# A change to a kernel

A Trainium2 kernel in Tile. Each change is traced through the code before it is run; then its result is given, and at the end why.

## The inputs

From the reference program:

~~~python
D_MODEL = 1024
BATCH = 1
SEQ = 1024
DEPTH = 2
MIX_WIDTH = D_MODEL
A_WIDTH = MIX_WIDTH // 2
B_WIDTH = MIX_WIDTH - A_WIDTH
A_HEADS = 4
A_V_HEAD = A_WIDTH // A_HEADS
A_QK_HEAD = A_V_HEAD // 2
B_HEAD = 64
B_Q_HEADS = B_WIDTH // B_HEAD
B_KV_HEADS = 2
B_REP = B_Q_HEADS // B_KV_HEADS
GRID_W = 64
ROPE_THETA = 10000.0
NUM_BUCKETS = 32
MAX_DISTANCE = 128
Q_BLOCK = 128
EPS = 1e-6
SPLIT_SIZES = [A_WIDTH, A_WIDTH, A_WIDTH, A_WIDTH,
               B_WIDTH, B_KV_HEADS * B_HEAD, B_KV_HEADS * B_HEAD, B_WIDTH]
IN_COLS = sum(SPLIT_SIZES)
SPLIT_POINTS = [int(v) for v in np.cumsum(SPLIT_SIZES)[:-1]]
kernel_name = "hymba_diffattn_gqa_axialrope_encoder"
_drawn_inputs = setup_inputs
def setup_inputs(seed: int = 0) -> dict:
    key = jax.random.key(seed)
    ks = jax.random.split(key, 10)
    f32 = jnp.float32
    x = jax.random.normal(ks[0], (BATCH, SEQ, D_MODEL), f32)
    rel_bias = 0.5 * jax.random.normal(ks[1], (NUM_BUCKETS, A_HEADS), f32)
    pre_norm_g = 1.0 + 0.05 * jax.random.normal(ks[2], (DEPTH, D_MODEL), f32)
    w_in = jax.random.normal(ks[3], (DEPTH, D_MODEL, IN_COLS), f32) * D_MODEL ** -0.5
    diff_lambda = 0.1 * jax.random.normal(ks[4], (DEPTH, 4, A_QK_HEAD), f32)
    diff_subln_g = 1.0 + 0.05 * jax.random.normal(ks[5], (DEPTH, A_V_HEAD), f32)
    q_norm_g = 1.0 + 0.05 * jax.random.normal(ks[6], (DEPTH, B_HEAD), f32)
    k_norm_g = 1.0 + 0.05 * jax.random.normal(ks[7], (DEPTH, B_HEAD), f32)
    w_out = jax.random.normal(ks[8], (DEPTH, MIX_WIDTH, D_MODEL), f32) * MIX_WIDTH ** -0.5
    post_norm_g = 1.0 + 0.05 * jax.random.normal(ks[9], (DEPTH, D_MODEL), f32)
    return {"x": x, "rel_bias": rel_bias, "pre_norm_g": pre_norm_g, "w_in": w_in,
            "diff_lambda": diff_lambda, "diff_subln_g": diff_subln_g,
            "q_norm_g": q_norm_g, "k_norm_g": k_norm_g, "w_out": w_out,
            "post_norm_g": post_norm_g}
def setup_inputs(seed=0):
    import zlib
    import numpy as np
    out = dict(_drawn_inputs(seed))
    spreads = {}
    factors = {'q_norm_g': 8.0, 'k_norm_g': 8.0}
    for name, (base, spread) in spreads.items():
        noise = np.random.default_rng([zlib.crc32(name.encode()), seed]).standard_normal(out[name].shape)
        drawn = base * np.exp(spread * noise) if base else spread * noise
        out[name] = __import__('jax').numpy.asarray(drawn.astype(out[name].dtype))
    for name, factor in factors.items():
        out[name] = (out[name] * factor).astype(out[name].dtype)
    return out
~~~

## The kernel

This version passes the check below. Parts that the changes do not touch are left out, as marked.

~~~python
import math
from contextlib import ExitStack
import concourse.bass as bass
import concourse.tile as tile
from concourse import mybir
from concourse.masks import make_identity
from concourse._compat import with_exitstack
F32 = mybir.dt.float32
F32R = mybir.dt.float32r
AF = mybir.ActivationFunctionType
ALU = mybir.AluOpType
AX = mybir.AxisListType
PSUM = bass.MemoryType.PSUM
DRAM = bass.MemoryType.DRAM
P = 128
S = 1024
D = 1024
NT = 8
# ... lines 19 to 26 stand in the diff
C_AQ, C_AK, C_AV, C_AG, C_BQ, C_BK, C_BG = 0, 512, 1024, 1536, 2048, 2560, 2816
@with_exitstack
# ... lines 29 to 34 stand in the diff
    sb = pool("sb", bufs=1)
    sm = pool("sm", bufs=1)
    ps = pool("ps", bufs=1, space=PSUM)
    dr = pool("dr", bufs=1, space=DRAM)
    uid = [0]
    def nm(p):
        uid[0] += 1
        return f"{p}{uid[0]}"
    def h_tile(shape, dt=F32):
        return sb.tile(shape, dt, tag="h", name=nm("h"), bufs=10)
    def w_tile(shape, dt=F32R):
        return sb.tile(shape, dt, tag="w", name=nm("w"), bufs=8)
    def e_tile(shape=(P, 1024), dt=F32):
        return sb.tile(list(shape), dt, tag="e", name=nm("e"), bufs=6)
    def y_tile(shape=(P, D), dt=F32):
        return sb.tile(list(shape), dt, tag="y", name=nm("y"), bufs=8)
    def o_tile(shape=(P, 512)):
        return sb.tile(list(shape), F32, tag="o", name=nm("o"), bufs=2)
    def s_tile(n=1, tag="s", bufs=12):
        return sm.tile([P, n], F32, tag=f"{tag}{n}", name=nm("s"), bufs=bufs)
    def ps_s(shape=(P, 1024), dt=F32):
        return ps.tile(list(shape), dt, tag="S", name=nm("pS"), bufs=2)
    def ps_t(shape=(P, 512), dt=F32):
        return ps.tile(list(shape), dt, tag="T", name=nm("pT"), bufs=2)
    def ps_o():
        return ps.tile([P, 512], F32, tag="O", name=nm("pO"), bufs=2)
    def d_tile(shape, name):
        return dr.tile(shape, F32, tag=name, name=name)
    def f(t):
        return t.bitcast(F32)
    def bcast_row(row, n):
        return row.broadcast_to([P, n])
# ... lines 67 to 99 stand in the diff
        per = 2048 // n
        for k0 in range(0, NK, per):
            raw = h_tile([P, per, n])
            hi = w_tile([P, per, n])
            lo = w_tile([P, per, n])
            step = per // 2
            for q in range(2):
                r0 = (k0 + q * step) * P
# ... lines 108 to 122 stand in the diff
            a, b = k // 4, k % 4
            mm3(dst, h[0][a][:, b, c0:c0 + P], h[1][a][:, b, c0:c0 + P], w[0][k], w[1][k], k)
    def mm_col(dst, h, w, cb):
        cs = slice(cb * P, cb * P + P)
        for k in range(NK):
            a, b = k // 4, k % 4
            mm3(dst, w[0][k][:, cs], w[1][k][:, cs], h[0][a][:, b, :], h[1][a][:, b, :], k)
    rep_d = d_tile([4, P, 2048], "rep_d")
    def build_bias_rows():
        rbT = s_tile(4, "rbT", 1)
        nc.sync.dma_start(rbT[:32], rel_bias)
        line_d = d_tile([4, 2048], "line_d")
        for j in range(2):
            oh = e_tile()
            nc.sync.dma_start(oh[:32], onehot[:, j * 1024:j * 1024 + 1024])
# ... lines 138 to 146 stand in the diff
    def prep(l):
        lam_init = 0.8 - 0.6 * math.exp(-0.3 * l)
        gsub = cst.tile([P, P], F32, tag="gsub", name=f"gsub{l}")
        neglam = cst.tile([P, 1], F32, tag="neglam", name=f"neglam{l}")
        tabs = h_tile([P, 4, NT, 64])
        dl = o_tile((P, 4, 64))
        nc.sync.dma_start(dl, diff_lambda[l:l + 1].broadcast_to([P, 4, 64]))
# ... lines 154 to 166 stand in the diff
            g = cst.tile([P, 64], F32, tag="ng", name=nm("ng"))
            gs = cst.tile([P, 64], F32, tag="ngs", name=nm("ngs"))
# ... lines 169 to 178 stand in the diff
    def first_weights(l):
        return load_w(w_in[l], C_BK, 256), load_w(w_in[l], C_BQ)
    def layer(l, hT, w_kv, w_q, tabs, gsub, neglam):
        last = l == DEPTH - 1
        lam_init = 0.8 - 0.6 * math.exp(-0.3 * l)
        wl = w_in[l]
        aq_d = d_tile([4, 64, 4, 1024], f"aq_d{l}")
        ak_d = d_tile([4, 2, P, S], f"ak_d{l}")
        av_d = d_tile([4, P, 2, NT, P], f"av_d{l}")
        bq_d = d_tile([4, P, 4, 512], f"bq_d{l}")
        bk_d = d_tile([P, 2, 2, S], f"bk_d{l}")
        bv_d = d_tile([P, 2, NT, P], f"bv_d{l}")
        ys = [None] * NT
        def gate_post(t, gi, src):
# ... lines 193 to 219 stand in the diff
            kk = e_tile((P, 2, 64))
# ... lines 221 to 229 stand in the diff
            def later():
# ... lines 231 to 255 stand in the diff
                                      f(sq_).rearrange("p (h j) c -> p h j c", j=2)[:, :, j, :])
            return later
        def av_post(t, src):
            sv = e_tile((P, 2, 512), F32R)
            split(sv[:, 0, :], sv[:, 1, :], src)
            for hl in range(2):
                nc.sync.dma_start(av_d[:, :, hl, t, :].rearrange("h p c -> p h c"),
                                  f(sv)[:, hl, :].rearrange("p (h c) -> p h c", c=P))
        queue = []
        def tok_chunk(w, post, n=512, tiles=range(NT), delay=2):
            for j, t in enumerate(tiles):
                pt = ps_o() if j % 2 else ps_s((P, 512))
                mm_tok(pt[:, :n], hT, t, w)
                while len(queue) >= delay:
                    queue.pop(0)()
                more = post(t, pt[:, :n])
                if more:
                    queue.append(more)
        def col_chunk(w, scale, store):
            for cb in range(4):
                pt = ps_s()
                for th in range(2):
                    mm_col(pt[:, th * 512:th * 512 + 512], hT[th], w, cb)
                    if queue and (cb or th):
# ... lines 280 to 287 stand in the diff
            for i in range(2):
                for c in range(2):
                    nc.sync.dma_start(dst[:, :, 2 * i + c, :],
                                      parts[i][c * 64:c * 64 + 64].rearrange("d (t k) -> d t k", k=P))
        def store_k(h, parts):
            for i in range(2):
                nc.sync.dma_start(ak_d[h, i], parts[i])
        lo4, hi4 = range(4), range(4, 8)
        tok_chunk(w_kv, bkv_post, 256, lo4, KD)
        tok_chunk(w_q, bq_post, 512, lo4, QD)
        tok_chunk(w_kv, bkv_post, 256, hi4, KD)
# ... lines 299 to 349 stand in the diff
            q = h_tile([P, 1536], F32R)
            for half in range(2):
                nc.sync.dma_start(f(q)[half * 64:half * 64 + 64, :1024], aq_d[h, :, g, :])
            nc.sync.dma_start(f(q)[:, 1024:], bq_d[h, :, g, :])
            return q
        def load_ak(h):
            K = h_tile([P, 2, S], F32R)
            for i in range(2):
                nc.sync.dma_start(f(K)[i * 64:i * 64 + 64], ak_d[h, i].rearrange("(c p) t -> p c t", p=64))
            T5 = h_tile([P, 1920])
            rows_h = rep_d[h]
            nc.sync.dma_start(T5, bass.AP(tensor=rows_h.tensor, offset=rows_h.offset + 127,
                                          ap=[[2047, P], [1, 1920]]))
            return K, T5
        def load_av(h):
            V = h_tile([P, 2, NT, P], F32R)
            nc.sync.dma_start(f(V), av_d[h])
            return V
        def load_bk(kv):
# ... lines 369 to 508 stand in the diff
            g_pre = e_tile()
            nc.sync.dma_start(g_pre, bcast_row(pre_norm_g[l + 1:l + 2, :], D))
        def mm_out(dst, yT, w):
            for k in range(NK):
                mm3(dst, yT[0][:, k, :], yT[1][:, k, :], w[0][k], w[1][k], k)
        def y_transposed(t):
            if t == NT - 1:
                yT = [e_tile((P, NK, P), F32R) for _ in range(2)]
            else:
                both = h_tile([P, 2, NK, P], F32R)
                yT = [both[:, i] for i in range(2)]
            for kh in range(2):
# ... lines 521 to 527 stand in the diff
        yTs = [y_transposed(0)]
        yn = [None] * NT
        ss = [[None] * NT for _ in range(2)]
        def out_half(nh, t, pY):
            if nh == 0:
# ... lines 533 to 549 stand in the diff
                nc.sync.dma_start(x1_d[rows, :], yn[t])
                prenorm_a(yn[t], g_pre, yn[t], xt)
        w = load_w(w_out[l], 0)
        for t in range(NT):
            pY = ps_o()
            mm_out(pY, yTs[t], w)
            if t + 1 < NT:
                yTs.append(y_transposed(t + 1))
            out_half(0, t, pY)
        w = load_w(w_out[l], 512)
        nxt = None
        if not last:
            nxt = (*first_weights(l + 1), *prep(l + 1))
        hN = []
        for t in range(NT):
            pY = ps_o()
            mm_out(pY, yTs[t], w)
            out_half(1, t, pY)
            finish(t)
            if not last:
                if t in (3, 6):
                    hN.append(new_h(t // 4))
                for u in {3: range(4), 6: (4, 5, 6), 7: (7,)}.get(t, ()):
                    prenorm_b(u, yn[u], hN[-1])
        return hN, nxt
    hT = [new_h(0), new_h(1)]
    given = None
    for t in range(NT):
        xt = y_tile()
        nc.sync.dma_start(xt, x[0, t * P:(t + 1) * P, :])
        if t == 0:
            g0 = e_tile()
            nc.sync.dma_start(g0, bcast_row(pre_norm_g[0:1, :], D))
        if t == 1:
            first = first_weights(0)
        if t == 4:
            given = (*first, *prep(0))
            build_bias_rows()
        ht = e_tile()
        prenorm_a(xt, g0, ht, ht)
        prenorm_b(t, ht, hT[t // 4])
    for l in range(DEPTH):
        hT, given = layer(l, hT, *given)
def _constants():
    import numpy as np
    rel = np.arange(2047) - 1023
    n = np.abs(rel)
    large = 8 + (np.log(np.maximum(n, 1).astype(np.float32) / np.float32(8))
                 / np.float32(math.log(16)) * np.float32(8)).astype(np.int32)
    bucket = np.where(rel > 0, 16, 0) + np.where(n < 8, n, np.minimum(large, 15))
    onehot = np.zeros((32, 2048), np.float32)
    onehot[bucket, np.arange(2047)] = 1.0
    inv = np.float32(10000.0) ** (-np.arange(0, 32, 2, dtype=np.float32) / np.float32(32))
    tok = np.arange(S)
    ang = np.concatenate([(tok // 64).astype(np.float32)[:, None] * inv,
                          (tok % 64).astype(np.float32)[:, None] * inv], axis=1)
    cos, sin = np.cos(ang), np.sin(ang)
    c2 = np.repeat(cos, 2, axis=1)
    s2 = np.stack([-sin, sin], axis=-1).reshape(S, 64)
    rope = np.stack([c2, s2]).reshape(2, NT, P, 64).transpose(2, 0, 1, 3)
    return onehot, np.ascontiguousarray(rope.astype(np.float32))
_INS = ['x', 'rel_bias', 'pre_norm_g', 'w_in', 'diff_lambda', 'diff_subln_g', 'q_norm_g', 'k_norm_g',
        'w_out', 'post_norm_g']
_OUTS = [((1, 1024, 1024), 'float32')]
def kernel(**inputs):
# ... lines 615 to 617 left out
    from concourse import mybir as _mybir
    from concourse.bass_utils import run_bass_kernel_spmd as _run
# ... lines 620 to 624 left out
    arrays, args = {}, []
    for name, a in named.items():
        arrays[f"in_{name}_dram"] = a
        args.append(nc.dram_tensor(f"in_{name}_dram", a.shape, _mybir.dt.from_np(a.dtype), kind="ExternalInput").ap())
    for i, (shape, dtype) in enumerate(_OUTS):
        dt = _mybir.dt.from_np(_np.dtype(dtype))
        args.append(nc.dram_tensor(f"out_{i}_dram", shape, dt, kind="ExternalOutput").ap())
    with _tile.TileContext(nc) as tc:
        hybrid_encoder(tc, *args)
    r = _run(nc, [arrays], core_ids=[0])
    got = tuple(r.results[0][f"out_{i}_dram"] for i in range(len(_OUTS)))
    return got[0]
~~~

## The check

Each version is built for the chip and then run in the instruction-level simulator with its race detector on. The run must end, and the outputs must be finite and agree with the reference within bounds. A version can fail by a data race, a semaphore race, a deadlock, NaN or inf, wrong values, a read of memory that it has not written, or a refusal by the build. The simulator fills memory that was never written with NaN and refuses most reads of bytes that still belong to an earlier tile. Tile gives a tile its slot at its first write; tiles of one tag take their slots in the order in which the code first writes them, while other ready work may be reordered; a deadlock over slots is found when the kernel is built. The race detector takes semaphore waits and drains, with what follows from them, as order. Queue order serves between TensorE's matmuls and transposes, except in the row-tile case below; on another engine it does not order a compute instruction's write after an earlier compute instruction's read, whatever the distance. It also counts as data races, when nothing orders them, two engines on one PSUM bank and 32-partition quadrant, reads included; two matmuls from different row tiles of one tiling mode into one bank and quadrant; and two Pool instructions in which different Q7 cores both read or both write the same 16 partitions, the cores being counted from each operand's start partition. A wait on an engine's compute instruction covers its earlier compute instructions. Most reads of SBUF or PSUM bytes last written under another tensor's name are refused, padding included.

## Change 1, to the kernel above

~~~diff
--- before.py
+++ after.py
@@ -19,8 +19,10 @@
 NK = 8
 DEPTH = 2
 EPS = 1e-6
-TD = 3
-PH = ()
+AD = 3
+BD = 2
+CD = 1
+PH = None
 YD = 2
 QD = 3
 KD = 3
@@ -29,6 +31,19 @@
 def hybrid_encoder(ctx, tc, x, rel_bias, pre_norm_g, w_in, diff_lambda, diff_subln_g,
                    q_norm_g, k_norm_g, w_out, post_norm_g, onehot, rope, out):
     nc = tc.nc
+    inorder = []
+    class Engine:
+        def __init__(self, eng):
+            self.eng = eng
+        def __getattr__(self, name):
+            fn = getattr(self.eng, name)
+            def call(*args, **kw):
+                ins = fn(*args, **kw)
+                if self.eng in inorder:
+                    tc.keep_in_program_order(ins)
+                return ins
+            return call
+    pe, dve, act, gps = Engine(nc.tensor), Engine(nc.vector), Engine(nc.scalar), Engine(nc.gpsimd)
     def pool(name, **kw):
         return ctx.enter_context(tc.tile_pool(name=name, **kw))
     cst = pool("cst", bufs=1)
@@ -67,33 +82,33 @@
     ident_w = e_tile((P, P))
     make_identity(nc, ident_w)
     identr = cst.tile([P, P], F32R, tag="identr", name="identr")
-    nc.vector.tensor_copy(identr, ident_w)
+    dve.tensor_copy(identr, ident_w)
     ident = f(identr)
     mhalf = cst.tile([P, 16], F32, tag="mhalf", name="mhalf")
-    nc.gpsimd.memset(mhalf, -0.5)
+    gps.memset(mhalf, -0.5)
     x1_d = d_tile([S, D], "x1_d")
     def rpow(dst, src, scale, eps):
         n = src.shape[-1]
-        nc.vector.tensor_scalar(dst, src, scale, eps, ALU.mult, ALU.add)
-        nc.gpsimd.tensor_tensor(dst, dst, mhalf[:, :n], ALU.pow)
+        dve.tensor_scalar(dst, src, scale, eps, ALU.mult, ALU.add)
+        gps.tensor_tensor(dst, dst, mhalf[:, :n], ALU.pow)
     def split(hi, lo, src):
-        nc.scalar.copy(hi, src)
-        nc.vector.tensor_tensor(lo, src, f(hi), ALU.subtract)
+        act.copy(hi, src)
+        dve.tensor_tensor(lo, src, f(hi), ALU.subtract)
     def new_h(th):
         return [[h_tile([P, 4, 512], F32R) for _ in range(2)] for _ in range(2)]
     def prenorm_a(xt, g, ht, junk):
         ss = s_tile()
-        nc.scalar.activation(junk, xt, AF.Square, accum_out=ss)
+        act.activation(junk, xt, AF.Square, accum_out=ss)
         rs = s_tile()
         rpow(rs, ss, 1.0 / D, EPS)
-        nc.vector.scalar_tensor_tensor(ht, xt, rs, g, ALU.mult, ALU.mult)
+        dve.scalar_tensor_tensor(ht, xt, rs, g, ALU.mult, ALU.mult)
     def prenorm_b(t, ht, hT):
         c0 = (t % 4) * P
         for kh in range(2):
             pT = ps_t((P, 4, P))
             for i in range(4):
                 k = kh * 4 + i
-                nc.tensor.transpose(pT[:, i, :], ht[:, k * P:(k + 1) * P], ident)
+                pe.transpose(pT[:, i, :], ht[:, k * P:(k + 1) * P], ident)
             split(hT[0][kh][:, :, c0:c0 + P], hT[1][kh][:, :, c0:c0 + P], pT)
     def load_w(src, c0, n=512):
         his, los = [], []
@@ -108,15 +123,15 @@
                 sl = slice(q * step, q * step + step)
                 nc.sync.dma_start(raw[:, sl, :],
                                   src[r0:r0 + step * P, c0:c0 + n].rearrange("(k p) c -> p k c", p=P))
-                nc.scalar.copy(hi[:, sl, :], raw[:, sl, :])
-                nc.gpsimd.tensor_tensor(lo[:, sl, :], raw[:, sl, :], f(hi[:, sl, :]), ALU.subtract)
+                act.copy(hi[:, sl, :], raw[:, sl, :])
+                gps.tensor_tensor(lo[:, sl, :], raw[:, sl, :], f(hi[:, sl, :]), ALU.subtract)
             his += [hi[:, i, :] for i in range(per)]
             los += [lo[:, i, :] for i in range(per)]
         return his, los
     def mm3(dst, xh, xl, wh, wl, k):
-        nc.tensor.matmul(dst, xh, wh, start=(k == 0), stop=False)
-        nc.tensor.matmul(dst, xh, wl, start=False, stop=False)
-        nc.tensor.matmul(dst, xl, wh, start=False, stop=(k == NK - 1))
+        pe.matmul(dst, xh, wh, start=(k == 0), stop=False)
+        pe.matmul(dst, xh, wl, start=False, stop=False)
+        pe.matmul(dst, xl, wh, start=False, stop=(k == NK - 1))
     def mm_tok(dst, hT, t, w):
         h, c0 = hT[t // 4], (t % 4) * P
         for k in range(NK):
@@ -138,9 +153,9 @@
             pl = ps_s()
             for i in range(2):
                 c = i * 512
-                nc.tensor.matmul(pl[:4, c:c + 512], rbT[:32], oh[:32, c:c + 512], start=True, stop=True)
+                pe.matmul(pl[:4, c:c + 512], rbT[:32], oh[:32, c:c + 512], start=True, stop=True)
             lt = e_tile()
-            nc.vector.tensor_scalar(lt[:4], pl[:4], -1.0, None, ALU.mult)
+            dve.tensor_scalar(lt[:4], pl[:4], -1.0, None, ALU.mult)
             nc.sync.dma_start(line_d[:, j * 1024:j * 1024 + 1024], lt[:4])
         for h in range(4):
             nc.sync.dma_start(rep_d[h], line_d[h:h + 1, :].broadcast_to([P, 2048]))
@@ -154,13 +169,13 @@
         lp = s_tile(2, "lp", 1)
         junk = o_tile((P, 64))
         for j in range(2):
-            nc.vector.tensor_tensor(junk, dl[:, 2 * j, :], dl[:, 2 * j + 1, :], ALU.mult)
-            nc.vector.tensor_reduce(out=lp[:, j:j + 1], in_=junk, axis=AX.X, op=ALU.add)
-        nc.scalar.activation(lp, lp, AF.Exp)
-        nc.vector.tensor_tensor(neglam, lp[:, 1:2], lp[:, 0:1], ALU.subtract)
-        nc.vector.tensor_scalar(neglam, neglam, 1.0, -lam_init, ALU.mult, ALU.add)
+            dve.tensor_tensor(junk, dl[:, 2 * j, :], dl[:, 2 * j + 1, :], ALU.mult)
+            dve.tensor_reduce(out=lp[:, j:j + 1], in_=junk, axis=AX.X, op=ALU.add)
+        act.activation(lp, lp, AF.Exp)
+        dve.tensor_tensor(neglam, lp[:, 1:2], lp[:, 0:1], ALU.subtract)
+        dve.tensor_scalar(neglam, neglam, 1.0, -lam_init, ALU.mult, ALU.add)
         nc.sync.dma_start(gsub, bcast_row(diff_subln_g[l:l + 1, :], P))
-        nc.vector.tensor_scalar(gsub, gsub, 1.0 - lam_init, None, ALU.mult)
+        dve.tensor_scalar(gsub, gsub, 1.0 - lam_init, None, ALU.mult)
         cs_t = e_tile((P, 2, NT, 64))
         nc.sync.dma_start(cs_t, rope)
         for j, gsrc in enumerate((q_norm_g, k_norm_g)):
@@ -169,10 +184,10 @@
             nc.sync.dma_start(g, bcast_row(gsrc[l:l + 1, :], 64))
             g2 = g.rearrange("p (i two) -> p i two", two=2)
             gs2 = gs.rearrange("p (i two) -> p i two", two=2)
-            nc.vector.tensor_copy(gs2[:, :, 0:1], g2[:, :, 1:2])
-            nc.vector.tensor_copy(gs2[:, :, 1:2], g2[:, :, 0:1])
+            dve.tensor_copy(gs2[:, :, 0:1], g2[:, :, 1:2])
+            dve.tensor_copy(gs2[:, :, 1:2], g2[:, :, 0:1])
             for i, gg in ((0, g), (1, gs)):
-                nc.vector.tensor_tensor(tabs[:, 2 * j + i], cs_t[:, i],
+                dve.tensor_tensor(tabs[:, 2 * j + i], cs_t[:, i],
                                         gg.rearrange("p (o c) -> p o c", o=1).broadcast_to([P, NT, 64]),
                                         ALU.mult)
         return tabs, gsub, neglam
@@ -193,27 +208,27 @@
             if ys[t] is None:
                 ys[t] = y_tile()
             dst = ys[t][:, gi * 512:gi * 512 + 512]
-            nc.scalar.activation(dst, src, AF.Silu)
+            act.activation(dst, src, AF.Silu)
             if gi == 0:
                 d4 = dst.rearrange("p (h c) -> p h c", c=P)
                 g4 = gsub.rearrange("p (o c) -> p o c", o=1).broadcast_to([P, 4, P])
-                nc.vector.tensor_tensor(d4, d4, g4, ALU.mult)
+                dve.tensor_tensor(d4, d4, g4, ALU.mult)
         def rope_norm(src, t, nh, tab, eps, scale, dst):
             sq = e_tile((P, nh, 64))
-            nc.scalar.activation(sq, src, AF.Square)
+            act.activation(sq, src, AF.Square)
             ms = s_tile(nh, "ms", 3)
-            nc.vector.tensor_reduce(out=ms, in_=sq, axis=AX.X, op=ALU.add)
+            dve.tensor_reduce(out=ms, in_=sq, axis=AX.X, op=ALU.add)
             ta = tabs[:, tab, t:t + 1, :].broadcast_to([P, nh, 64])
             tb = tabs[:, tab + 1, t:t + 1, :].broadcast_to([P, nh, 64])
-            nc.vector.tensor_tensor(dst, src, ta, ALU.mult)
+            dve.tensor_tensor(dst, src, ta, ALU.mult)
             s4 = src.rearrange("p h (i two) -> p h i two", two=2)
             q4 = sq.rearrange("p h (i two) -> p h i two", two=2)
             b4 = tb.rearrange("p h (i two) -> p h i two", two=2)
             for a in range(2):
-                nc.vector.tensor_tensor(q4[:, :, :, a], s4[:, :, :, 1 - a], b4[:, :, :, a], ALU.mult)
-            nc.vector.tensor_tensor(dst, dst, sq, ALU.add)
+                dve.tensor_tensor(q4[:, :, :, a], s4[:, :, :, 1 - a], b4[:, :, :, a], ALU.mult)
+            dve.tensor_tensor(dst, dst, sq, ALU.add)
             rpow(ms, ms, scale, eps)
-            nc.vector.tensor_tensor(dst, dst, ms.rearrange("p (h o) -> p h o", o=1).broadcast_to([P, nh, 64]),
+            dve.tensor_tensor(dst, dst, ms.rearrange("p (h o) -> p h o", o=1).broadcast_to([P, nh, 64]),
                                     ALU.mult)
         def bkv_post(t, src):
             kv = src.rearrange("p (h c) -> p h c", c=64)
@@ -221,9 +236,9 @@
             rope_norm(kv[:, 0:2], t, 2, 2, EPS, 1.0 / 64, kk)
             st = y_tile((P, 2, 2, 2, 64), F32R)
             for dup in range(2):
-                nc.scalar.copy(st[:, :, 0, dup, :], kk)
+                act.copy(st[:, :, 0, dup, :], kk)
             for dup in range(2):
-                nc.vector.tensor_tensor(st[:, :, 1, dup, :], kk, f(st[:, :, 0, 0, :]), ALU.subtract)
+                dve.tensor_tensor(st[:, :, 1, dup, :], kk, f(st[:, :, 0, 0, :]), ALU.subtract)
             sv = e_tile((P, 2, 2, 64), F32R)
             split(sv[:, :, 0, :], sv[:, :, 1, :], kv[:, 2:4])
             nc.sync.dma_start(bv_d[:, :, t, :], f(sv).rearrange("p h a c -> p h (a c)"))
@@ -231,25 +246,25 @@
                 pk = ps_t((P, 4, P), F32R)
                 for hh in range(2):
                     for hl in range(2):
-                        nc.tensor.transpose(pk[:, hh * 2 + hl, :],
+                        pe.transpose(pk[:, hh * 2 + hl, :],
                                             st[:, hh, hl].rearrange("p a c -> p (a c)"), identr)
                 sk = y_tile((P, 4, P), F32R)
-                nc.scalar.copy(sk, f(pk))
+                act.copy(sk, f(pk))
                 nc.sync.dma_start(bk_d[:, :, :, t * P:(t + 1) * P].rearrange("p a b c -> p (a b) c"), f(sk))
             return later
         def bq_post(t, src):
             qq = e_tile((P, 8, 64))
             rope_norm(src.rearrange("p (h c) -> p h c", c=64), t, 8, 0, 64 * EPS, 1.0, qq)
             st = y_tile((P, 8, 2, 64), F32R)
-            nc.scalar.copy(st[:, :, 0, :], qq)
-            nc.gpsimd.tensor_tensor(st[:, :, 1, :], qq, f(st[:, :, 0, :]), ALU.subtract)
+            act.copy(st[:, :, 0, :], qq)
+            gps.tensor_tensor(st[:, :, 1, :], qq, f(st[:, :, 0, :]), ALU.subtract)
             def later():
                 sq_ = y_tile((P, 8, P), F32R)
                 for hh in range(2):
                     pq = ps_t((P, 4, P), F32R)
                     for i in range(4):
-                        nc.tensor.transpose(pq[:, i, :], st[:, hh * 4 + i].rearrange("p a c -> p (a c)"), identr)
-                    nc.scalar.copy(sq_[:, hh * 4:hh * 4 + 4, :], f(pq))
+                        pe.transpose(pq[:, i, :], st[:, hh * 4 + i].rearrange("p a c -> p (a c)"), identr)
+                    act.copy(sq_[:, hh * 4:hh * 4 + 4, :], f(pq))
                 c0 = (t % 2) * P
                 for j in range(2):
                     nc.sync.dma_start(bq_d[:, :, t // 2, j * 256 + c0:j * 256 + c0 + P].rearrange("h p c -> p h c"),
@@ -280,8 +295,8 @@
                         queue.pop(0)()
                 hi = e_tile(dt=F32R)
                 lo = e_tile(dt=F32R)
-                nc.scalar.activation(hi, pt, AF.Copy, scale=scale)
-                nc.vector.scalar_tensor_tensor(lo, pt, scale, f(hi), ALU.mult, ALU.subtract)
+                act.activation(hi, pt, AF.Copy, scale=scale)
+                dve.scalar_tensor_tensor(lo, pt, scale, f(hi), ALU.mult, ALU.subtract)
                 store(cb, (f(hi), f(lo)))
         def store_q(h, parts):
             dst = aq_d[h].rearrange("d g (t x k) -> d (g t) x k", t=2, x=4)
@@ -299,51 +314,195 @@
         tok_chunk(w_q, bq_post, 512, hi4, QD)
         col_chunk(load_w(wl, C_AQ), -0.125, store_q)
         col_chunk(load_w(wl, C_AK), 1.0, store_k)
+        inorder[:] = [nc.tensor]
         tok_chunk(load_w(wl, C_AV), av_post)
         tok_chunk(load_w(wl, C_AG), lambda t, s: gate_post(t, 0, s))
         tok_chunk(load_w(wl, C_BG), lambda t, s: gate_post(t, 1, s))
-        av_parts, trans, late = [], [], []
-        def tick():
-            for i, (n, fn) in enumerate(late):
-                late[i] = (n - 1, fn)
-            while late and late[0][0] <= 0:
-                late.pop(0)[1]()
-        def step(unit, out=None):
-            more = unit()
-            tick()
-            ready = bool(av_parts)
-            while len(trans) >= TD:
-                trans.pop(0)()
-            if ready:
-                av_parts.pop(0)()
-            def run():
-                more()
-                if out:
-                    av_parts.extend(out)
-            trans.append(run)
-        def flush():
-            while trans or av_parts or late:
-                tick()
-                if trans:
-                    trans.pop(0)()
-                if av_parts:
-                    av_parts.pop(0)()
-        def transpose_probs(e, aT, qi, pool_halves=()):
+        now = [0]
+        trans, parts, later_q = [], [], []
+        def after(delay, fn):
+            later_q.append((now[0] + delay, fn))
+        def run_later():
+            due = [fn for n, fn in later_q if n <= now[0]]
+            later_q[:] = [(n, fn) for n, fn in later_q if n > now[0]]
+            for fn in due:
+                fn()
+        def transpose_unit(e, aT, qi, pool_half):
             c0 = qi * P
+            rest = []
             for kh in range(2):
                 pT = ps_t((P, 4, P))
                 for i in range(4):
                     k = kh * 4 + i
-                    nc.tensor.transpose(pT[:, i, :], e[:, k * P:(k + 1) * P], ident)
+                    pe.transpose(pT[:, i, :], e[:, k * P:(k + 1) * P], ident)
                 hi = aT[0][:, kh * 4:kh * 4 + 4, c0:c0 + P]
                 lo = aT[1][:, kh * 4:kh * 4 + 4, c0:c0 + P]
-                if kh in pool_halves:
+                if kh == pool_half:
                     full = e[:, kh * 512:kh * 512 + 512].rearrange("p (k c) -> p k c", c=P)
-                    nc.scalar.copy(full, pT)
-                    nc.vector.tensor_copy(hi, full)
-                    nc.gpsimd.tensor_tensor(lo, full, f(hi), ALU.subtract)
+                    act.copy(full, pT)
+                    def fin(hi=hi, lo=lo, full=full):
+                        dve.tensor_copy(hi, full)
+                        gps.tensor_tensor(lo, full, f(hi), ALU.subtract)
                 else:
-                    split(hi, lo, pT)
+                    act.copy(hi, pT)
+                    def fin(hi=hi, lo=lo, pT=pT):
+                        dve.tensor_tensor(lo, pT, f(hi), ALU.subtract)
+                rest.append(fin)
+            return rest
+        def tick(item, nxt):
+            rest = []
+            if trans and trans[0][0] <= now[0]:
+                rest = trans.pop(0)[1]()
+            if item:
+                item[0]()
+            if nxt:
+                nxt()
+            if parts:
+                parts.pop(0)()
+            if item:
+                item[1]()
+            for fn in rest:
+                fn()
+            run_later()
+            now[0] += 1
+        def a_items(q, K, T5, t, qi, aT, r0, out):
+            bias = T5[:, 896 - P * t:896 - P * t + 1024]
+            es = [None, None]
+            sums = s_tile(2, "asum", 4)
+            items = []
+            for c in range(2):
+                def scores(c=c, box=[]):
+                    pS = ps_s()
+                    for i in range(2):
+                        x0 = qi * 512 + i * 256 + c * P
+                        for kh in range(2):
+                            n = slice(kh * 512, kh * 512 + 512)
+                            pe.matmul(pS[:, n], q[:, x0:x0 + P], K[:, c, n], start=(i == 0), stop=(i == 1))
+                    return pS
+                def reduce(pS, c=c):
+                    es[c] = e_tile()
+                    m = s_tile()
+                    dve.tensor_tensor_reduce(out=es[c], in0=pS, in1=bias, op0=ALU.add, op1=ALU.min,
+                                             scale=1.0, scalar=3.0e38, accum_out=m)
+                    return m
+                def expo(pS, m, c=c):
+                    act.activation(es[c], es[c], AF.Exp, bias=m, scale=-1.0, accum_out=sums[:, c:c + 1])
+                    if c == 1:
+                        after(CD, combine)
+                items.append((scores, reduce, expo))
+            def combine():
+                rec = s_tile(2, "arec", 4)
+                dve.reciprocal(rec, sums)
+                cc = s_tile()
+                dve.scalar_tensor_tensor(cc, sums[:, 0:1], neglam, rec[:, 1:2], ALU.mult, ALU.mult)
+                dve.tensor_copy(r0[:, qi:qi + 1], rec[:, 0:1])
+                a, b = es
+                gps.tensor_scalar(b, b, cc, 0.0, ALU.mult, ALU.add)
+                gps.tensor_tensor(a, a, b, ALU.add)
+                def go():
+                    rest = transpose_unit(a, aT, qi, None)
+                    if out:
+                        parts.extend(out)
+                    return rest
+                trans.append((now[0] + AD, go))
+            return items
+        def a_out(h, g, V, aT, r0):
+            box = []
+            def part(i):
+                if i == 0:
+                    box.append(ps_o())
+                pO = box[0][:, 0:256]
+                for k in (2 * i, 2 * i + 1):
+                    pe.matmul(pO, V[:, 0, k, :], aT[0][:, k, :], start=(k == 0), stop=False)
+                    pe.matmul(pO, V[:, 0, k, :], aT[1][:, k, :], start=False, stop=False)
+                    pe.matmul(pO, V[:, 1, k, :], aT[0][:, k, :], start=False, stop=(k == NK - 1))
+                if i == 3:
+                    after(1, lambda: finish(box[0]))
+            def finish(pO):
+                oT = o_tile((P, 256))
+                act.copy(oT, pO[:, 0:256])
+                p4 = pO[:, 256:512].rearrange("p (q c) -> p q c", c=P)
+                def norm():
+                    for qi in range(2):
+                        pe.transpose(p4[:, qi, :], oT[:, qi * P:(qi + 1) * P], ident)
+                    ms = s_tile(2, "oms", 3)
+                    for qi in range(2):
+                        act.activation(oT[:, :P], p4[:, qi, :], AF.Square, accum_out=ms[:, qi:qi + 1])
+                    fr = s_tile(2, "ofr", 3)
+                    def power():
+                        dve.tensor_tensor(fr, r0, r0, ALU.mult)
+                        dve.tensor_tensor(ms, ms, fr, ALU.mult)
+                        dve.tensor_scalar(ms, ms, 1.0 / P, EPS, ALU.mult, ALU.add)
+                        gps.tensor_tensor(ms, ms, mhalf[:, :2], ALU.pow)
+                        def write():
+                            dve.tensor_tensor(fr, ms, r0, ALU.mult)
+                            for qi in range(2):
+                                yv = ys[g * 2 + qi][:, h * P:(h + 1) * P]
+                                dve.scalar_tensor_tensor(yv, p4[:, qi, :], fr[:, qi:qi + 1], yv, ALU.mult, ALU.mult)
+                        after(YD, write)
+                    after(1, power)
+                after(1, norm)
+            return [lambda i=i: part(i) for i in range(4)]
+        def b_items(q, K, j, qi, bT, sr, out):
+            es = []
+            def scores():
+                pS = ps_s()
+                x0 = 1024 + j * 256 + qi * P
+                for i in range(2):
+                    for kh in range(2):
+                        n = slice(kh * 512, kh * 512 + 512)
+                        pe.matmul(pS[:, n], q[:, x0:x0 + P], K[:, i, n], start=(i == 0), stop=(i == 1))
+                return pS
+            def reduce(pS):
+                m = s_tile()
+                dve.tensor_reduce(out=m, in_=pS, axis=AX.X, op=ALU.max, negate=True)
+                return m
+            def expo(pS, m):
+                e = e_tile()
+                act.activation(e, pS, AF.Exp, bias=m, scale=1.0, accum_out=sr[:, j * 2 + qi:j * 2 + qi + 1])
+                def go():
+                    rest = transpose_unit(e, bT[j], qi, PH)
+                    if out:
+                        parts.extend(out)
+                    return rest
+                trans.append((now[0] + BD, go))
+            return [(scores, reduce, expo)]
+        def b_out(hp, g, BV, bT, sr):
+            kv = hp // 2
+            box = []
+            def part(j, i):
+                if not box:
+                    box.extend([ps_o(), o_tile((P, 256))])
+                pO = box[0][:, j * 256:j * 256 + 256]
+                for k in range(4 * i, 4 * i + 4):
+                    pe.matmul(pO, BV[:, kv, k, :], bT[j][0][:, k, :], start=(k == 0), stop=False)
+                    pe.matmul(pO, BV[:, kv, k, :], bT[j][1][:, k, :], start=False, stop=(k == NK - 1))
+                if i == 1:
+                    after(1, lambda: finish(j, *box))
+            def finish(j, pO, oT):
+                mine = slice(j * 64, j * 64 + 64)
+                other = slice(64 - j * 64, 128 - j * 64)
+                cols = slice(j * 256, j * 256 + 256)
+                act.copy(oT[mine], pO[other, cols])
+                def add():
+                    dve.tensor_tensor(oT[mine], oT[mine], pO[mine, cols], ALU.add)
+                    if j == 1:
+                        after(1, write)
+                after(1, add)
+                def write():
+                    dve.reciprocal(sr, sr)
+                    p4 = pO[:, 0:256].rearrange("p (q c) -> p q c", c=P)
+                    for qi in range(2):
+                        pe.transpose(p4[:, qi, :], oT[:, qi * P:(qi + 1) * P], ident)
+                    def store():
+                        for qi in range(2):
+                            for jj in range(2):
+                                c0 = 512 + hp * P + jj * 64
+                                yv = ys[g * 2 + qi][:, c0:c0 + 64]
+                                dve.scalar_tensor_tensor(yv, p4[:, qi, jj * 64:jj * 64 + 64],
+                                                         sr[:, jj * 2 + qi:jj * 2 + qi + 1], yv, ALU.mult, ALU.mult)
+                    after(1, store)
+            return [[lambda j=j, i=i: part(j, i) for i in range(2)] for j in range(2)]
         def new_probs():
             return [w_tile([P, NK, 256]) for _ in range(2)]
         def load_q(h, g):
@@ -369,140 +528,55 @@
             K = h_tile([P, 2, S], F32R)
             nc.sync.dma_start(f(K), bk_d[:, kv])
             return K
-        def a_unit(q, K, T5, t, qi, aT, r0):
-            bias = T5[:, 896 - P * t:896 - P * t + 1024]
-            es = []
-            sums = s_tile(2, "asum", 4)
-            for c in range(2):
-                pS = ps_s()
-                for i in range(2):
-                    x0 = qi * 512 + i * 256 + c * P
-                    for kh in range(2):
-                        n = slice(kh * 512, kh * 512 + 512)
-                        nc.tensor.matmul(pS[:, n], q[:, x0:x0 + P], K[:, c, n], start=(i == 0), stop=(i == 1))
-                e = e_tile()
-                m = s_tile()
-                nc.vector.tensor_tensor_reduce(out=e, in0=pS, in1=bias, op0=ALU.add, op1=ALU.min,
-                                               scale=1.0, scalar=3.0e38, accum_out=m)
-                nc.scalar.activation(e, e, AF.Exp, bias=m, scale=-1.0, accum_out=sums[:, c:c + 1])
-                es.append(e)
-            rec = s_tile(2, "arec", 4)
-            nc.vector.reciprocal(rec, sums)
-            cc = s_tile()
-            nc.vector.scalar_tensor_tensor(cc, sums[:, 0:1], neglam, rec[:, 1:2], ALU.mult, ALU.mult)
-            nc.vector.tensor_copy(r0[:, qi:qi + 1], rec[:, 0:1])
-            a, b = es
-            nc.gpsimd.tensor_scalar(b, b, cc, 0.0, ALU.mult, ALU.add)
-            nc.gpsimd.tensor_tensor(a, a, b, ALU.add)
-            return lambda: transpose_probs(a, aT, qi)
-        def a_out(h, g, V, aT, r0):
-            box = []
-            def part(i):
-                if i == 0:
-                    box.append(ps_o())
-                pO = box[0][:, 0:256]
-                for k in range(4 * i, 4 * i + 4):
-                    nc.tensor.matmul(pO, V[:, 0, k, :], aT[0][:, k, :], start=(k == 0), stop=False)
-                    nc.tensor.matmul(pO, V[:, 0, k, :], aT[1][:, k, :], start=False, stop=False)
-                    nc.tensor.matmul(pO, V[:, 1, k, :], aT[0][:, k, :], start=False, stop=(k == NK - 1))
-                if i == 1:
-                    finish(box[0])
-            def finish(pO):
-                oT = o_tile((P, 256))
-                nc.scalar.copy(oT, pO[:, 0:256])
-                p4 = pO[:, 256:512].rearrange("p (q c) -> p q c", c=P)
-                for qi in range(2):
-                    nc.tensor.transpose(p4[:, qi, :], oT[:, qi * P:(qi + 1) * P], ident)
-                ms = s_tile(2, "oms", 3)
-                for qi in range(2):
-                    nc.scalar.activation(oT[:, :P], p4[:, qi, :], AF.Square, accum_out=ms[:, qi:qi + 1])
-                fr = s_tile(2, "ofr", 3)
-                nc.vector.tensor_tensor(fr, r0, r0, ALU.mult)
-                nc.vector.tensor_tensor(ms, ms, fr, ALU.mult)
-                nc.vector.tensor_scalar(ms, ms, 1.0 / P, EPS, ALU.mult, ALU.add)
-                nc.gpsimd.tensor_tensor(ms, ms, mhalf[:, :2], ALU.pow)
-                def write():
-                    nc.vector.tensor_tensor(fr, ms, r0, ALU.mult)
-                    for qi in range(2):
-                        yv = ys[g * 2 + qi][:, h * P:(h + 1) * P]
-                        nc.vector.scalar_tensor_tensor(yv, p4[:, qi, :], fr[:, qi:qi + 1], yv, ALU.mult, ALU.mult)
-                late.append((YD, write))
-            return [lambda i=i: part(i) for i in range(2)]
-        def b_unit(q, K, j, qi, aT, sr):
-            pS = ps_s()
-            x0 = 1024 + j * 256 + qi * P
-            for kh in range(2):
-                n = slice(kh * 512, kh * 512 + 512)
-                nc.tensor.matmul(pS[:, n], q[:, x0:x0 + P], K[:, 0, n], start=True, stop=False)
-                nc.tensor.matmul(pS[:, n], q[:, x0:x0 + P], K[:, 1, n], start=False, stop=True)
-            m = s_tile()
-            nc.vector.tensor_reduce(out=m, in_=pS, axis=AX.X, op=ALU.max, negate=True)
-            e = e_tile()
-            nc.scalar.activation(e, pS, AF.Exp, bias=m, scale=1.0, accum_out=sr[:, j * 2 + qi:j * 2 + qi + 1])
-            return lambda: transpose_probs(e, aT, qi, PH)
-        def b_out(hp, g, BV, aTs, sr):
-            kv = hp // 2
-            box = []
-            def part(j, i):
-                if not box:
-                    box.extend([ps_o(), o_tile((P, 256))])
-                pO = box[0][:, j * 256:j * 256 + 256]
-                for k in range(4 * i, 4 * i + 4):
-                    nc.tensor.matmul(pO, BV[:, kv, k, :], aTs[j][0][:, k, :], start=(k == 0), stop=False)
-                    nc.tensor.matmul(pO, BV[:, kv, k, :], aTs[j][1][:, k, :], start=False, stop=(k == NK - 1))
-                if i == 1:
-                    finish(j, *box)
-            def finish(j, pO, oT):
-                mine = slice(j * 64, j * 64 + 64)
-                other = slice(64 - j * 64, 128 - j * 64)
-                cols = slice(j * 256, j * 256 + 256)
-                nc.scalar.copy(oT[mine], pO[other, cols])
-                nc.vector.tensor_tensor(oT[mine], oT[mine], pO[mine, cols], ALU.add)
-                if j == 0:
-                    return
-                nc.vector.reciprocal(sr, sr)
-                p4 = pO[:, 0:256].rearrange("p (q c) -> p q c", c=P)
-                for qi in range(2):
-                    nc.tensor.transpose(p4[:, qi, :], oT[:, qi * P:(qi + 1) * P], ident)
-                for qi in range(2):
-                    for jj in range(2):
-                        c0 = 512 + hp * P + jj * 64
-                        yv = ys[g * 2 + qi][:, c0:c0 + 64]
-                        nc.vector.scalar_tensor_tensor(yv, p4[:, qi, jj * 64:jj * 64 + 64],
-                                                       sr[:, jj * 2 + qi:jj * 2 + qi + 1], yv, ALU.mult, ALU.mult)
-            return [[lambda j=j, i=i: part(j, i) for i in range(2)] for j in range(2)]
-        q_next = load_q(0, 0)
-        ak_next = load_ak(0)
-        BK = load_bk(0)
-        BV = None
-        for h in range(4):
-            KA, T5 = ak_next
-            VA = load_av(h)
-            if h == 0:
-                BV = h_tile([P, 2, NT, P], F32R)
-                nc.sync.dma_start(f(BV), bv_d)
-            if h == 2:
-                BK = load_bk(1)
-            for g in range(4):
-                q = q_next
-                if (h, g) != (3, 3):
-                    q_next = load_q(h + (g + 1) // 4, (g + 1) % 4)
-                if g == 0 and h < 3:
-                    ak_next = load_ak(h + 1)
-                aT = new_probs()
-                bT = [None, None]
-                r0 = s_tile(2, "r0", 4)
-                sr = s_tile(4, "sr", 4)
-                a_parts = a_out(h, g, VA, aT, r0)
-                b_parts = b_out(h, g, BV, bT, sr)
-                step(lambda: a_unit(q, KA, T5, g * 2, 0, aT, r0))
-                for j in range(2):
-                    bT[j] = new_probs()
-                    for qi in range(2):
-                        step(lambda: b_unit(q, BK, j, qi, bT[j], sr), b_parts[j] if qi else None)
-                    if j == 0:
-                        step(lambda: a_unit(q, KA, T5, g * 2 + 1, 1, aT, r0), a_parts)
-        flush()
+        state = {"q": load_q(0, 0), "ak": load_ak(0), "bk": load_bk(0)}
+        def all_items():
+            for h in range(4):
+                KA, T5 = state["ak"]
+                VA = load_av(h)
+                if h == 0:
+                    state["bv"] = h_tile([P, 2, NT, P], F32R)
+                    nc.sync.dma_start(f(state["bv"]), bv_d)
+                if h == 2:
+                    state["bk"] = load_bk(1)
+                BK, BV = state["bk"], state["bv"]
+                for g in range(4):
+                    q = state["q"]
+                    if (h, g) != (3, 3):
+                        state["q"] = load_q(h + (g + 1) // 4, (g + 1) % 4)
+                    if g == 0 and h < 3:
+                        state["ak"] = load_ak(h + 1)
+                    aT = new_probs()
+                    bT = [None, None]
+                    r0 = s_tile(2, "r0", 4)
+                    sr = s_tile(4, "sr", 4)
+                    a_parts = a_out(h, g, VA, aT, r0)
+                    b_parts = b_out(h, g, BV, bT, sr)
+                    yield from a_items(q, KA, T5, g * 2, 0, aT, r0, None)
+                    for j in range(2):
+                        bT[j] = new_probs()
+                        for qi in range(2):
+                            yield from b_items(q, BK, j, qi, bT, sr, b_parts[j] if qi else None)
+                        if j == 0:
+                            yield from a_items(q, KA, T5, g * 2 + 1, 1, aT, r0, a_parts)
+        inorder[:] = [nc.tensor, nc.vector, nc.scalar, nc.gpsimd]
+        stream = all_items()
+        ahead = next(stream)
+        held = ahead[0]()
+        while ahead:
+            cur, pS = ahead, held
+            ahead = next(stream, None)
+            got = []
+            def reduce():
+                got.append(cur[1](pS))
+            def expo():
+                cur[2](pS, got[0])
+            def scores():
+                got.append(ahead[0]())
+            tick((reduce, expo), scores if ahead else None)
+            held = got[1] if ahead else None
+        while trans or parts or later_q:
+            tick(None, None)
+        inorder[:] = []
         g_post = e_tile()
         nc.sync.dma_start(g_post, bcast_row(post_norm_g[l:l + 1, :], D))
         if not last:
@@ -521,7 +595,7 @@
                 pT = ps_t((P, 4, P))
                 for i in range(4):
                     k = kh * 4 + i
-                    nc.tensor.transpose(pT[:, i, :], ys[t][:, k * P:(k + 1) * P], ident)
+                    pe.transpose(pT[:, i, :], ys[t][:, k * P:(k + 1) * P], ident)
                 sl = slice(kh * 4, kh * 4 + 4)
                 split(yT[0][:, sl, :], yT[1][:, sl, :], pT)
             return yT
@@ -533,17 +607,17 @@
                 yn[t] = y_tile()
             j = o_tile()
             ss[nh][t] = s_tile(1, "oss", 12)
-            nc.scalar.activation(j, pY, AF.Square, accum_out=ss[nh][t])
-            nc.scalar.copy(yn[t][:, nh * 512:nh * 512 + 512], pY)
+            act.activation(j, pY, AF.Square, accum_out=ss[nh][t])
+            act.copy(yn[t][:, nh * 512:nh * 512 + 512], pY)
         def finish(t):
             rows = slice(t * P, (t + 1) * P)
             xt = e_tile()
             nc.sync.dma_start(xt, x[0, rows, :] if l == 0 else x1_d[rows, :])
             rs = s_tile()
-            nc.vector.tensor_tensor(rs, ss[0][t], ss[1][t], ALU.add)
+            dve.tensor_tensor(rs, ss[0][t], ss[1][t], ALU.add)
             rpow(rs, rs, 1.0 / D, EPS)
-            nc.vector.scalar_tensor_tensor(yn[t], yn[t], rs, g_post, ALU.mult, ALU.mult)
-            nc.vector.tensor_tensor(yn[t], yn[t], xt, ALU.add)
+            dve.scalar_tensor_tensor(yn[t], yn[t], rs, g_post, ALU.mult, ALU.mult)
+            dve.tensor_tensor(yn[t], yn[t], xt, ALU.add)
             if last:
                 nc.sync.dma_start(out[0, rows, :], yn[t])
             else:
~~~

### Trace

1. The diff in order.
 - Constants: `TD`/`PH=()` become `AD=3, BD=2, CD=1, PH=None`; `YD=2` stays.
 - `Engine` wrapper: `pe, dve, act, gps` forward to the engines and call `tc.keep_in_program_order(ins)` when the engine is in `inorder`.
 - Hunks from `identr` to `store_k`, and the `y_transposed`/`out_half`/`finish` hunks: renames to the wrappers.
 - `inorder[:] = [nc.tensor]` before the AV chunk; all four compute engines before the attention stream; cleared after it.
 - `tick`, `after`, `run_later`, `transpose_unit` replace `step`/`flush`/`transpose_probs`; tag T (2 slots), tag w.
 - `a_items`, `b_items`: scores in tag S (2), `e` (6), `s1`, `asum2`, `arec2`.
 - `a_out` has four parts and `b_out` two per `j`, with their endings spread over later ticks; tag O (2 slots), tag o (2 slots).
 - `all_items` generator and the driving loop.

2. Wrapper. `call` returns `ins` and passes arguments through, and `if self.eng in inorder` is tested at call time. During the stream each of PE, DVE, ACT and Pool is therefore held to code order. No operand changes in the renames. The consequence to watch is a slot wait: an instruction that waits for a slot blocks everything later on its own engine. Closed as a rename; the order matters below.

3. Closures in the driver. `got` receives `m` from `reduce` first, then the next `pS` from `scores`, since `tick` calls `item[0]()`, then `nxt()`, then `item[1]()`. `expo` uses `got[0]`, and `held = got[1]`. All run inside the same iteration, so late binding of `cur` and `pS` does no harm. In `all_items`, `bT` is a list read when `go` runs, after `bT[j] = new_probs()`. Closed.

4. Tick numbering. Each (h, g) gives eight items: A0c0, A0c1, B00, B01, A1c0, A1c1, B10, B11, so group 0 has ticks 0 to 7 and group 1 has 8 to 15.
 - B00's `expo` in tick 2 appends a transpose due at 4.
 - A0c1's `expo` in tick 1 does `after(CD, combine)`; `combine` runs at the end of tick 2 and appends a transpose due at 2+3=5.
 - B01 (tick 3) is due at 5, behind A0 in the list, so it runs at 6.
 - B10 runs at 8. A1's `combine` is in tick 6, due 9. B11 runs at 10.
 The period is 8: 4, 5, 6, 8, 9, 10, then 12, 13, 14, 16, 17, 18.

5. Tag S. Scores of item n+1 are written in tick n and need the slot of item n-1, last read by `reduce` (A) or `expo` (B) in tick n-1. These are earlier in the code on every engine, so no cycle. Tag T: a unit takes both slots, and its `fin` closures release them in the same tick, before the next unit. Closed for both.

6. Tag e, six slots. At tick 5 the live tiles are A0's `a` (transposed at the head of tick 5), B01, A1c0 and the new A1c1; A0's `b` went in tick 2 and B00 in tick 4. Six suffice. Tag w, eight slots: first writes at ticks 4 (`bT[0]`), 5 (`aT`), 8 (`bT[1]`), 12 (next `bT[0]`), 13 (next `aT`). The tick 13 request reuses the first `bT[0]`, whose parts run in ticks 6 and 7. Closed.

7. Does a part read `lo` before it is written? In tick 6, `rest = trans.pop(0)[1]()` runs B01's `go`, which calls `transpose_unit` and then `parts.extend(out)`. `parts` was empty. Later in the same tick `parts.pop(0)()` runs `part(0, 0)`, whose `pe.matmul(pO, BV[:, kv, k, :], bT[j][1][:, k, :], ...)` reads all 256 columns of `lo`. Columns 128 to 255 are written by `fin`, called only in `for fn in rest: fn()`, after the part. The old code guarded this with `ready = bool(av_parts)`, taken before the transposes. The read comes before the write in code order, so it meets bytes left by an earlier w tile. That is a fault of kind G when simulated. The same happens for A1 in tick 9.

8. Tag O, two slots: who holds them? The parts queue is:
 - ticks 6, 7: b(0,0), b(0,1);
 - ticks 9 to 12: the four A parts;
 - ticks 13, 14: b(1,0), b(1,1), which were queued at tick 10;
 - B01 of group 1 is transposed at tick 14 and queues its parts; tick 14 still pops b(1,1), so group 1's b(0,0) comes at tick 15.
 First writes of O tiles: B box of group 0 at tick 6, A box at tick 9, B box of group 1 at tick 15.

9. Releases. A box: part 3 at tick 12 does `after(1, ...finish)`, so `finish` is at 13, `norm` at 14, `power` at 15, and `after(YD, write)` puts `write` at 17; `write` reads `p4` of that box on DVE. B box: part (1,1) at tick 14, `finish` 15, `add` 16, `write` 17, `store` 18; `store` reads `p4` on DVE. So at tick 15 both slots are held, the earlier release being the DVE reads at the end of tick 17.

10. Could DVE reach that `write` while PE waits at tick 15? PE's order in tick 15 is: scores of item 16 (`nxt()`), then the part that needs an O slot. DVE can run tick 16's `reduce`, since scores 16 precede the blocked matmul. In tick 17, `item[0]()` emits `reduce` of item 17 before `run_later()` emits `write`. That `reduce` reads scores 17, which PE emits in tick 16, after the blocked part. PE's part waits for DVE's `write`; DVE's `write` is behind `reduce` 17; `reduce` 17 waits for PE's scores 17, behind the part. That is a cycle.

11. Is there a way out? The B box releases still later, at 18. `h_tile`, `s_tile` and tag o play no part. Both engines are in `inorder` from `inorder[:] = [nc.tensor, nc.vector, nc.scalar, nc.gpsimd]`, so neither can move the blocked instruction aside. As a count: each period of eight ticks asks for an O slot over ticks 6 to 18 (12) and 9 to 17 (8), 20 slot-ticks against 2 × 8 = 16. The kernel before let the other engines' ready work be reordered, and its endings followed the parts directly. The Trainium skill's PSUM page gives 8 banks; S takes four, T two and O two, so all eight are in use.

12. Remaining places. The `finish` copies between partitions 64 to 127 and 0 to 63 are as before. `oT` with tag o has two slots: A's from tick 13 and B's from its first write at 15; PE's last reads are at ticks 14 and 17, before the next pair in code. The Pool operands are all in SBUF, `b`, `a`, `ms`, `mhalf` among them, so the skill's rule that GpSimd cannot touch PSUM is kept.

13. Weighing. Two faults stand: the read of `lo` ahead of its write (tick 6), seen only when the program runs, and the slot cycle over tag O at ticks 15 to 17 of layer 0, which depends on no schedule choice since both engines are pinned. A cycle over slots is found while the kernel is built, so it is met first. The forecast is a deadlock, with the unwritten read as the next fault behind it.

Verdict before the run: it deadlocks (chance of passing: 3 in 100).

### Result

The version deadlocked.

~~~text
DeadlockException: Deadlock detected!
Tile ng1320_7235 (needed by I-7237, InstDMACopy from kernel.py::184) is waiting for a slot of tag 'ng' of pool 'cst' (bufs=1); all of that tag's slots are held by ng1318_7228.
Tile pO422_2871 (needed by I-2873, InstMatmult from kernel.py::41) is waiting for a slot of tag 'O' of pool 'ps' (bufs=2); all of that tag's slots are held by pO354_2591, pO380_2684.
Tile h528_3393 (needed by I-3394, InstDMACopy from kernel.py::525) is waiting for a slot of tag 'h' of pool 'sb' (bufs=10); all of that tag's slots are held by h307_2448, h308_2451, h309_2453, h310_2455, h311_2457, h313_2463, h314_2466, h359_2612, h414_2855, h471_3124.
If the tiles on a line above must be live at the same time, raise bufs= for their tag or give some of them another tag.
  line 706, in kernel: with _tile.TileContext(nc) as tc:
~~~

## Trying a fix

Steps 8 to 10 found it: `pO422_2871` is group 1's B box at tick 15; `pO354_2591` and `pO380_2684` are group 0's B and A boxes. The `ng1320_7235` and `h528_3393` lines follow. Endings must finish sooner; step 7's early part needs a readiness test.

~~~diff
--- before.py
+++ after.py
@@ -24,5 +24,5 @@
 CD = 1
 PH = None
-YD = 2
+YD = 1
 QD = 3
 KD = 3
@@ -351,4 +351,5 @@
             return rest
         def tick(item, nxt):
+            ready = bool(parts)
             rest = []
             if trans and trans[0][0] <= now[0]:
@@ -358,5 +359,5 @@
             if nxt:
                 nxt()
-            if parts:
+            if ready:
                 parts.pop(0)()
             if item:
@@ -418,5 +419,5 @@
                     pe.matmul(pO, V[:, 1, k, :], aT[0][:, k, :], start=False, stop=(k == NK - 1))
                 if i == 3:
-                    after(1, lambda: finish(box[0]))
+                    after(0, lambda: finish(box[0]))
             def finish(pO):
                 oT = o_tile((P, 256))
@@ -441,5 +442,5 @@
                                 dve.scalar_tensor_tensor(yv, p4[:, qi, :], fr[:, qi:qi + 1], yv, ALU.mult, ALU.mult)
                         after(YD, write)
-                    after(1, power)
+                    power()
                 after(1, norm)
             return [lambda i=i: part(i) for i in range(4)]
@@ -479,5 +480,5 @@
                     pe.matmul(pO, BV[:, kv, k, :], bT[j][1][:, k, :], start=False, stop=(k == NK - 1))
                 if i == 1:
-                    after(1, lambda: finish(j, *box))
+                    after(0, lambda: finish(j, *box))
             def finish(j, pO, oT):
                 mine = slice(j * 64, j * 64 + 64)
@@ -502,5 +503,5 @@
                                 dve.scalar_tensor_tensor(yv, p4[:, qi, jj * 64:jj * 64 + 64],
                                                          sr[:, jj * 2 + qi:jj * 2 + qi + 1], yv, ALU.mult, ALU.mult)
-                    after(1, store)
+                    store()
             return [[lambda j=j, i=i: part(j, i) for i in range(2)] for j in range(2)]
         def new_probs():
~~~

With `ready`, group 1's parts run at ticks 16-17 (B), 18-21 (A) and 22-23 (B). A's box ends at 23, before the next B box at 24; B's box ends at 25, before the next A box at 26. Every O request then follows a release in code order. Later parts keep w tiles longer: four pairs at tick 21, exactly eight slots. Tag h also peaks at ten. A fault hidden by the deadlock remains the main risk. Chance of passing: 77 in 100.

The patched version passed the check.

The run confirms that the patched version builds and passes the check; it was not run on a chip. The patch cures the fault: in code order, each request for a slot of tag O once both are taken now follows the release of the box that it replaces. It gives up part of the change's spread, with `YD = 1`, two endings at `after(0, ...)`, and `power()` and `store()` called directly. No run tested `ready` or any one of those delays alone.

## Why change 1 failed

When all slots of its tag are held, a tile gets one only once a holder has had its last use, and a pinned engine that waits for one cannot go on to its later instructions. That the tile waits because all slots of its tag are held comes from the message, the second rule from `inorder`. Before the change nothing pinned the engines, and of the endings only the last write of `a_out` was deferred, through `late`; the ending of `b_out` followed its part at once.

On a chip. The build stops while the instructions are being ordered, so no program exists and nothing reaches a chip.

The trace in hindsight. Steps 8 to 10 decided it, and their ticks recount exactly. Step 7 says "The old code guarded this with `ready = bool(av_parts)`"; in fact `transpose_probs` wrote `lo` through `split` before `av_parts.extend(out)`. Step 11 says "its endings followed the parts directly"; the old `a_out` put its last write in `late` with `YD`. Step 12 says B's `oT` runs "from its first write at 15"; `finish(0)` first writes it at tick 8. It also puts the reads of tick 17 "before the next pair in code"; the next group's `finish(0)` writes its `oT` earlier in that tick than B's transposes, which does no harm because A's slot of tag o is free after tick 14. Step 7's second fault, `lo` read before `fin` writes it, was not shown by any run; in the patched version `ready`, taken at the head of `tick`, holds a unit's parts until the tick after its `fin` closures.

To carry over. When a change pins engines to code order and spreads a tile's last readers over later ticks, list each tile's first-write and last-use tick against the slot count. Then check that the release does not stand behind work that the blocked engine emits after its slot request.
